# A change to a kernel

A Trainium2 kernel in raw Bass for eight cores. Each change is traced through the code before it is run; then its result is given, and at the end why.

## The inputs

From the reference program:

~~~python
D_MODEL = 1024
BATCH = 8
SEQ = 4096
DEPTH = 1
HEAD_DIM = 64
HEADS_PER_GROUP = 4
DILATION_PATTERNS = ((128, 1), (512, 4), (2048, 16))
N_ATTN_GROUPS = len(DILATION_PATTERNS)
N_ATTN_HEADS = N_ATTN_GROUPS * HEADS_PER_GROUP
ATTN_WIDTH = N_ATTN_HEADS * HEAD_DIM
ATTN_OUT_WIDTH = HEADS_PER_GROUP * HEAD_DIM
N_BUCKETS = 32
MAX_DISTANCE = 2048
SSM_WIDTH = D_MODEL // 2
SSM_GROUP = 16
SSM_GROUPS = SSM_WIDTH // SSM_GROUP
SSM_STATE = 64
DT_MIN = 1e-3
DT_MAX = 1e-1
D_FF = 4 * D_MODEL
ALPHA = (2.0 * DEPTH) ** 0.25
BETA = (8.0 * DEPTH) ** -0.25
LN_EPS = 1e-5
NEG_INF = -1e30
IN_WIDTH = 3 * ATTN_WIDTH + SSM_WIDTH + 2 * D_MODEL
SPLITS = (ATTN_WIDTH, 2 * ATTN_WIDTH, 3 * ATTN_WIDTH, 3 * ATTN_WIDTH + SSM_WIDTH)
kernel_name = "hybrid_s5_dilated_attn_gated_deepnorm"
def setup_inputs(seed: int = 0) -> dict:
    key = jax.random.key(seed)
    ks = jax.random.split(key, 24)
    nrm = jax.random.normal
    sd = D_MODEL ** -0.5
    x = nrm(ks[0], (BATCH, SEQ, D_MODEL), jnp.float32)
    w_in = jnp.concatenate([
        nrm(ks[1], (DEPTH, D_MODEL, 2 * ATTN_WIDTH)) * sd,
        nrm(ks[2], (DEPTH, D_MODEL, ATTN_WIDTH)) * (BETA * sd),
        nrm(ks[3], (DEPTH, D_MODEL, SSM_WIDTH)) * sd,
        nrm(ks[4], (DEPTH, D_MODEL, 2 * D_MODEL)) * sd,
    ], axis=-1)
    b_gate = 0.02 * nrm(ks[5], (DEPTH, 2 * D_MODEL))
    lambda_re = -0.5 + 0.01 * nrm(ks[6], (DEPTH, SSM_GROUPS, SSM_STATE))
    lambda_im = jnp.broadcast_to(math.pi * jnp.arange(SSM_STATE, dtype=jnp.float32),
                                 (DEPTH, SSM_GROUPS, SSM_STATE)) + 0.0
    log_dt = jax.random.uniform(ks[7], (DEPTH, SSM_GROUPS), jnp.float32,
                                math.log(DT_MIN), math.log(DT_MAX))
    bs = (2.0 * SSM_GROUP) ** -0.5
    ssm_b_re = nrm(ks[8], (DEPTH, SSM_GROUPS, SSM_STATE, SSM_GROUP)) * bs
    ssm_b_im = nrm(ks[9], (DEPTH, SSM_GROUPS, SSM_STATE, SSM_GROUP)) * bs
    ssm_c_re = nrm(ks[10], (DEPTH, SSM_GROUPS, SSM_GROUP, SSM_STATE)) * 0.5
    ssm_c_im = nrm(ks[11], (DEPTH, SSM_GROUPS, SSM_GROUP, SSM_STATE)) * 0.5
    ssm_d = nrm(ks[12], (DEPTH, SSM_GROUPS, SSM_GROUP))
    w_glu = nrm(ks[13], (DEPTH, SSM_WIDTH, 2 * SSM_WIDTH)) * SSM_WIDTH ** -0.5
    w_ssm_proj = nrm(ks[14], (DEPTH, SSM_WIDTH, D_MODEL)) * SSM_WIDTH ** -0.5
    rel_bias = 0.1 * nrm(ks[15], (N_BUCKETS, N_ATTN_HEADS))
    w_attn_proj = nrm(ks[16], (DEPTH, ATTN_OUT_WIDTH, D_MODEL)) * ATTN_OUT_WIDTH ** -0.5
    w_out = nrm(ks[17], (DEPTH, D_MODEL, D_MODEL)) * (BETA * sd)
    ln1_g = 1.0 + 0.02 * nrm(ks[18], (DEPTH, D_MODEL))
    ln1_b = 0.02 * nrm(ks[19], (DEPTH, D_MODEL))
    w_up = nrm(ks[20], (DEPTH, D_MODEL, D_FF)) * (BETA * sd)
    w_down = nrm(ks[21], (DEPTH, D_FF, D_MODEL)) * (BETA * D_FF ** -0.5)
    ln2_g = 1.0 + 0.02 * nrm(ks[22], (DEPTH, D_MODEL))
    ln2_b = 0.02 * nrm(ks[23], (DEPTH, D_MODEL))
    return {"x": x, "w_in": w_in, "b_gate": b_gate, "lambda_re": lambda_re,
            "lambda_im": lambda_im, "log_dt": log_dt, "ssm_b_re": ssm_b_re,
            "ssm_b_im": ssm_b_im, "ssm_c_re": ssm_c_re, "ssm_c_im": ssm_c_im,
            "ssm_d": ssm_d, "w_glu": w_glu, "w_ssm_proj": w_ssm_proj,
            "rel_bias": rel_bias, "w_attn_proj": w_attn_proj, "w_out": w_out,
            "ln1_g": ln1_g, "ln1_b": ln1_b, "w_up": w_up, "w_down": w_down,
            "ln2_g": ln2_g, "ln2_b": ln2_b}
~~~

## The kernel

This version passes the check below. Parts that the changes do not touch are left out, as marked.

~~~python
import math
from contextlib import ExitStack
import numpy as np
import concourse.bass as bass
import concourse.mybir as mybir
from concourse.bass_utils import run_bass_kernel_spmd
F32 = mybir.dt.float32
BF16 = mybir.dt.bfloat16
AF = mybir.ActivationFunctionType
ALU = mybir.AluOpType
D = 1024
L = 4096
NCORES = 8
DFF = 4096
INW = 4864
ALPHA = 2.0 ** 0.25
LN_EPS = 1e-5
NEG = -30000.0
TWO_PI = 6.283185
MAGIC = 12582912.0
DIL = (1, 4, 16)
KB = 1024
BASE = 16512
def _t5_bucket_np(dist):
    max_exact = 16
    d = np.maximum(dist, 1).astype(np.float32)
    large = max_exact + (np.log(d / np.float32(max_exact)) / np.float32(math.log(2048 / max_exact))
                         * np.float32(32 - max_exact)).astype(np.int32)
    large = np.minimum(large, 31)
    return np.where(dist < max_exact, dist, large)
def _layout(items):
    cols, off = {}, 0
    for name, n in items:
        cols[name] = (off, n)
        off += n
    return cols, off
SP_COLS, SP_N = _layout((("ident", 128), ("kvals", 16), ("sgn", 1), ("lamre", 32), ("lamim", 32), ("logdt", 32),
                         ("bgate", 16), ("iota", 512), ("maskM", 128)))
SP_EARLY = SP_COLS["iota"][0]
SB_COLS, SB_N = _layout((("drep", 32), ("b1", 512), ("b2raw", 512), ("c1raw", 512), ("c2", 512)))
def _put(a, cols, name, v):
    o, n = cols[name]
    a[:, o:o + n] = np.asarray(v, np.float32).reshape(128, n)
# ... lines 44 to 58 left out
def build_smalls_b(b_re, b_im, c_re, c_im, d_skip):
    a = np.zeros((128, SB_N), np.float32)
    _put(a, SB_COLS, "drep", np.repeat(d_skip.T, 8, axis=0))
    bre, bim = b_re.transpose(1, 0, 2), b_im.transpose(1, 0, 2)
    _put(a, SB_COLS, "b1", np.concatenate([bre, bim], 0))
    _put(a, SB_COLS, "b2raw", np.concatenate([bim, bre], 0))
    cre, cim = c_re.transpose(2, 0, 1), c_im.transpose(2, 0, 1)
    _put(a, SB_COLS, "c1raw", np.concatenate([cre, cim], 0))
    _put(a, SB_COLS, "c2", np.concatenate([cim, cre], 0))
    return a
ORDER = (1, 2, 0)
def build_bias_tables(rel_bias):
    out = np.full((6, 128, 2, 256), NEG, np.float32)
    j = np.arange(128)[:, None]
    a = np.arange(256)[None, :]
    rel = a - j
    valid = (rel >= 0) & (rel <= 128)
    for rho in range(6):
        hp, g = rho // 3, ORDER[rho % 3]
        idx = _t5_bucket_np(np.maximum(rel, 0) * DIL[g])
        for h in range(2):
            out[rho, :, h, :] = np.where(valid, rel_bias[idx, g * 4 + hp * 2 + h], np.float32(NEG))
    return out
KB = 1024
def build_program():
    nc = bass.Bass("TRN2", target_bir_lowering=False)
    es = ExitStack()
    def dram_in(name, shape):
        return nc.dram_tensor(name, list(shape), F32, kind="ExternalInput").ap()
    def sem(name):
        return es.enter_context(nc.semaphore(name))
    def sems(name, n):
        return [sem(f"{name}{i}") for i in range(n)]
    def sb(name, off, shape, dt=F32):
        n = int(np.prod(shape))
        h = nc.alloc_sbuf_tensor_at(name, [128, n], dt, offset=BASE + off)
        v = h[:, :]
        if len(shape) > 1:
            names = " ".join(f"a{i}" for i in range(len(shape)))
            v = v.rearrange(f"p ({names}) -> p {names}", **{f"a{i}": int(s) for i, s in enumerate(shape)})
        return v
# ... lines 100 to 104 left out
    smP_d = dram_in("smalls_p", [128, SP_N])
    smB_d = dram_in("smalls_b", [128, SB_N])
    w_glu_d = dram_in("w_glu", [128, 4, 1024])
    biasT_d = dram_in("bias_t", [6, 128, 2, 256])
# ... lines 109 to 114 left out
    out_d = nc.dram_tensor("out", [L, D], F32, kind="ExternalOutput").ap()
    xT_d = dram_in("xT", [8, 128, 8, 512])
    ud_d = nc.dram_tensor("u_scratch", [2, 512, 8, 256], BF16, kind="Internal").ap()
    yd_d = nc.dram_tensor("ssm_scratch", [4, 512, 8, 128], BF16, kind="Internal").ap()
    v_d = nc.dram_tensor("v_scratch", [3, 2, 128, 32, 192], BF16, kind="Internal").ap()
    qk_d = nc.dram_tensor("qk_scratch", [4, 2, 128, 4096], BF16, kind="Internal").ap()
    rec_d = nc.dram_tensor("rec_scratch", [8, 2, 1024], F32, kind="Internal").ap()
    h_d = nc.dram_tensor("h_scratch", [L, D], F32, kind="Internal").ap()
    hb_d = nc.dram_tensor("hb_scratch", [L, D], BF16, kind="Internal").ap()
    ps = es.enter_context(nc.psum_tensor("ps", [128, 4096], F32))
# ... lines 125 to 133 left out
    def sp_(name):
        o, n = SP_COLS[name]
        return smP[:, o:o + n]
# ... lines 137 to 143 left out
    SEQ = (2, 3, 4, 5, 0, 1)
    NU, NA = 176, 48
    def unit(n):
        if n < NA:
            b, i = n // 6, n % 6
            return ("u", b, i) if i < 4 else ("q", 0, b) if i == 4 else ("k", 0, b)
        k8, i = (n - NA) // 8, (n - NA) % 8
        if i in (0, 2, 4):
            return ("v", 3 * k8 + i // 2, 0)
        x = 5 * k8 + (0, 0, 0, 1, 0, 2, 3, 4)[i]
        return ("q" if x % 16 < 8 else "k", 1 + x // 16, x % 8)
    def evicted(n):
        q = unit(n)[0] == "q"
        return s_ed if q else s_ea, sum((unit(i)[0] == "q") == q for i in range(n + 1))
    def last_unit(kind, seq):
        return max(n for n in range(NU) if unit(n)[0] == kind and unit(n)[1] == seq)
    SLOTS = 18
    def slot_units(i):
        return [NA + j for j in range(128 * i // SLOTS, 128 * (i + 1) // SLOTS)]
# ... lines 163 to 166 left out
    wv = [sb(f"wv{i}", (203, 96)[i] * KB, [8, 256], BF16) for i in range(2)]
    UTs = [[sb(f"UTs{half}{m}", (70, 118)[half] * KB + m * 4 * KB, [8, 256], BF16) for m in range(4)] for half in range(2)]
    VSt = [sb(f"VSt{i}", 90 * KB + i * 3 * KB, [2, 4, 192], BF16) for i in range(2)]
    qk = [[sb(f"{'qk'[w]}T{i}", 102 * KB + i * 16 * KB + w * 8 * KB, [L], BF16) for w in range(2)] for i in range(2)]
    d_wu, d_xT, d_wqk, d_wv = sems("d_wu", 4), sems("d_xT", 8), sems("d_wqk", 2), sems("d_wv", 2)
    d_ust, d_vst = sem("d_ust"), sems("d_vst", 2)
    d_qst = [sems("d_qst", 2), sems("d_kst", 2)]
    s_un, s_ea, s_ed, s_one = sem("unit_matmul"), sem("unit_copied_act"), sem("unit_copied_dve"), sem("v_ones")
    def dil_of(rho):
        return DIL[ORDER[rho % 3]]
    def load_x(e, b):
        e.dma_start(out=xT[:, :, b * 512:(b + 1) * 512], in_=xT_d[b]).then_inc(d_xT[b], 16)
    def load_first(e):
        for m_ in range(4):
            if m_ < 2:
                k = slice(m_ * 4, m_ * 4 + 4)
                e.dma_start(out=xT[:, k, 0:512], in_=xT_d[0][:, k, :]).then_inc((d_wu, d_xT)[m_][0], 16)
            e.dma_start(out=wu[m_], in_=wu_d[m_]).then_inc(d_wu[m_], 16)
    def idle_work(e, count):
        for _ in range(count):
            e.matmul(bank[7], fill[:, 0:128], fill, start=True, stop=True)
    def project_first(e):
        e.wait_ge(s_fill, 1)
        idle_work(e, 32)
        for m_ in range(4):
            e.wait_ge(d_wu[m_], 16 if m_ else 32)
            for kc in range(8):
                if m_ == 0 and kc == 4:
                    idle_work(e, 8)
                    e.wait_ge(d_xT[0], 16)
                m = e.matmul(bank[m_], wu[m_][:, kc, :], xT[:, kc, 0:512], start=kc == 0, stop=kc == 7)
            m.then_inc(s_un, 1)
    def load_wqk(e, seq):
        e.dma_start(out=wqk[seq % 2], in_=wqk_d[seq]).then_inc(d_wqk[seq % 2], 16)
    def load_wv(e, gi):
        e.dma_start(out=wv[gi % 2], in_=wv_d[gi]).then_inc(d_wv[gi % 2], 16)
    def project(e, n):
        kind, a, blk = unit(n)
        bk = bank[n % 4]
        if n >= 4:
            e.wait_ge(*evicted(n - 4))
        if kind == "u":
            if blk == 0:
                e.wait_ge(d_xT[a], 16)
            for kc in range(8):
                m = e.matmul(bk, wu[blk][:, kc, :], xT[:, kc, a * 512:(a + 1) * 512], start=kc == 0, stop=kc == 7)
        elif kind == "v":
            d = DIL[ORDER[a // 16]]
            nblk = 32 // d
            xTd = xT.rearrange("p k (i a d) -> p k d i a", a=128, d=d)
            if a % 16 == 0:
                e.wait_ge(d_wv[a // 16 % 2], 16 * (a // 32 + 1))
            for j in range(2):
                t = 2 * (a % 16) + j
                for kc in range(8):
                    m = e.matmul(bk[:, j * 256:(j + 1) * 256], xTd[:, kc, t // nblk, t % nblk, :], wv[a // 16 % 2][:, kc, :],
                                 start=kc == 0, stop=kc == 7)
        else:
            w = "qk".index(kind)
            if w == 0 and blk == 0:
                e.wait_ge(d_wqk[a % 2], 16 * (a // 2 + 1))
            for kc in range(8):
                m = e.matmul(bk, wqk[a % 2][:, kc, w * 128:(w + 1) * 128], xT[:, kc, blk * 512:(blk + 1) * 512],
                             start=kc == 0, stop=kc == 7)
        m.then_inc(s_un, 1)
    def evict_u(e, n):
        b, m_ = unit(n)[1:]
        e.wait_ge(s_un, n + 1)
        c0 = b % 4 * 64
        e.copy(UTs[b // 4][m_][:, :, c0:c0 + 64], bank[n % 4].rearrange("p (c s) -> p s c", s=8)).then_inc(s_ea, 1)
    def qk_views(n):
        kind, seq, nt = unit(n)
        w = "qk".index(kind)
        d = dil_of(SEQ[seq])
        dst = qk[seq % 2][w].rearrange("p (r j) -> p r j", r=d)[:, :, nt * 512 // d:(nt + 1) * 512 // d]
        return dst, bank[n % 4].rearrange("p (j r) -> p r j", r=d)
    def evict_q(e, n):
        _, seq, nt = unit(n)
        if nt == 0 and seq >= 2:
            e.wait_ge(d_qst[0][seq % 2], 16 * (seq // 2))
        if nt == 0 and seq == 1:
            e.wait_ge(d_ust, 128)
        dst, src = qk_views(n)
        e.wait_ge(s_un, n + 1)
        e.tensor_scalar(dst, src, 0.125, None, ALU.mult).then_inc(s_ed, 1)
    def evict_k(e, n):
        _, seq, nt = unit(n)
        if nt == 0 and seq >= 2:
            e.wait_ge(d_qst[1][seq % 2], 16 * (seq // 2))
        if nt == 0 and seq == 1:
            e.wait_ge(d_ust, 128)
        dst, src = qk_views(n)
        e.wait_ge(s_un, n + 1)
        e.copy(dst, src).then_inc(s_ea, 1)
    def evict_v(e, n):
        y = unit(n)[1]
        w = y // 2
        if y == 0:
            e.wait_ge(s_one, 2)
        if y % 2 == 0 and w >= 2:
            e.wait_ge(d_vst[w % 2], 16 * (w // 2))
        e.wait_ge(s_un, n + 1)
        src = bank[n % 4].rearrange("p (t q b c) -> p t q b c", t=2, q=2, b=2)
        for hp in range(2):
            dst = VSt[w % 2][:, hp, y % 2 * 2:y % 2 * 2 + 2, :].rearrange("p t (b c) -> p t b c", b=3)[:, :, 0:3:2, :]
            m = e.copy(dst, src[:, :, hp])
        m.then_inc(s_ea, 1)
        if y % 2:
            e.wait_ge(*evicted(n))
            t0 = (w % 8) * 4
            e.dma_start(out=v_d[w // 8].rearrange("q p t c -> p q t c")[:, :, t0:t0 + 4, :], in_=VSt[w % 2]).then_inc(d_vst[w % 2], 16)
    MT, L1b, L2b, WS1T, WS2T = [[sb(f"{nm}{i}", (134, 70)[i] * KB + k * 4 * KB, [16, 128], BF16) for i in range(2)]
                                for k, nm in enumerate(("MT", "L1b", "L2b", "WS1T", "WS2T"))]
    R4 = 154 * KB
    smB = sb("smB", R4, [SB_N])
    argm, magp, magn, turns, fr, msf, c16, s16 = [sb(nm, R4 + SB_N * 4 + i * 2 * KB, [32, 16]) for i, nm in enumerate(
        ("argm", "magp", "magn", "turns", "fr", "msf", "c16", "s16"))]
    Pc, Ps, Nc, Ns, Xb, Yb = argm, magp, turns, magn, fr, msf
    GB = 4
    o4 = R4 + SB_N * 4 + 16 * KB
    outA = [sb(f"outA{i}", o4 + i * 2 * KB, [GB, 16, 8]) for i in range(2)]
    outB = [sb(f"outB{i}", o4 + 4 * KB + i * 2 * KB, [GB, 16, 8]) for i in range(2)]
    def sb_at(name):
        return R4 + SB_COLS[name][0] * 4
    AB1f = [sb(f"AB1f{i}", (o4 + 8 * KB, sb_at("b1"))[i], [GB, 16, 8]) for i in range(2)]
    L1f = [sb(f"L1f{i}", (o4 + 10 * KB, sb_at("b2raw"))[i], [GB, 16, 8]) for i in range(2)]
    WS1f = [sb(f"WS1f{i}", (o4 + 12 * KB, sb_at("c1raw"))[i], [GB, 16, 8], BF16) for i in range(2)]
    WS2f = [sb(f"WS2f{i}", (o4 + 14 * KB, R4 + SB_N * 4 + 12 * KB)[i], [GB, 16, 8], BF16) for i in range(2)]
    mtmp = [sb(f"mtmp{i}", (o4 + 8 * KB, sb_at("b1"))[i], [GB, 128]) for i in range(2)]
    dg = [sb(f"dg{i}", (98 + 2 * i) * KB, [GB, 128]) for i in range(2)]
    dt_, lrdt, th, den, t32a, t32b, kre, kim = [sb(nm, (o4 + 16 * KB if i < 6 else o0 + 1024) + i * 128, [32]) for i, nm in enumerate(
        ("dt", "lrdt", "th", "den", "t32a", "t32b", "kre", "kim"))]
    tx = sb("tx", o4, [32, 16])
    def sb_(name):
        o, n = SB_COLS[name]
        return smB[:, o:o + n]
    g16 = "p (g h) -> p g h"
    b1, b2raw = sb_("b1").rearrange(g16, g=32), sb_("b2raw").rearrange(g16, g=32)
    c1raw, c2 = sb_("c1raw").rearrange(g16, g=32), sb_("c2").rearrange(g16, g=32)
    b2, c1 = c16, s16
    d_smB = sem("d_smB")
    s_sv, s_sa = sem("setup_dve"), sem("setup_act")
    s_oa, s_ob, s_cb = sem("outer_dve"), sem("outer_pool"), sem("outer_joined")
    s_pw, s_mt, s_mm, s_ws, s_lb, s_dg = (sem("setup_pe"), sem("mt_masked"), sem("mt_done"), sem("ws_copied"),
                                          sem("l1_copied"), sem("skip_diag"))
    NGB = 32 // GB
    OUT = ((Nc, 0, Xb, Ns, 0, Yb), (Pc, 0, c1, Ps, 0, c2), (Ps, 0, c1, Pc, 0, c2),
           (Pc, 8, Xb, Ps, 8, Yb), (Ps, 8, Xb, Pc, 8, Yb))
    fl = "p g h s -> p g (h s)"
    rows = [bank[6 + k].bitcast(BF16) for k in range(2)]
    def outer_in(tab, k0, vec, g0):
        return (tab[:, g0:g0 + GB, None, k0:k0 + 8].to_broadcast([128, GB, 16, 8]),
                vec[:, g0:g0 + GB, :, None].to_broadcast([128, GB, 16, 8]))
    def of_groups(m, g0):
        return m[g0 // 16][:, g0 % 16:g0 % 16 + GB, :]
    def pe_matrices(e, gb):
        e.wait_ge(s_cb, 5 * gb + 2)
        if gb >= 2:
            e.wait_ge(s_mt, gb - 1)
        for g in range(GB):
            m = e.matmul(bank[4 + gb % 2][:, g * 128:(g + 1) * 128], AB1f[gb % 2][:, g].rearrange("p h s -> p (h s)"),
                         L1f[gb % 2][:, g].rearrange("p h s -> p (h s)"), start=True, stop=True)
        m.then_inc(s_pw, 1)
        for k, WSf in enumerate((WS1f, WS2f)):
            e.wait_ge(s_cb, 5 * gb + 4 + k)
            if gb:
                e.wait_ge(s_ws, 2 * gb - 1 + k)
            for j in range(GB):
                t = e.transpose(rows[k][:, j * 128:(j + 1) * 128], WSf[gb % 2][:, j].rearrange("p h s -> p (h s)"), identb)
            t.then_inc(s_pw, 1)
    def act_matrices(e, gb):
        g0 = gb * GB
        o_ = SB_COLS["drep"][0]
        e.wait_ge(s_cb, 5 * gb + 2)
        if g0 == 16:
            e.wait_ge(d_ust, 64)
        e.copy(of_groups(L1b, g0), L1f[gb % 2].rearrange(fl)).then_inc(s_lb, 1)
        if gb >= 2:
            e.wait_ge(s_mm, gb - 1)
        for j in range(GB):
            t = e.activation(dg[gb % 2][:, j, :], ident_f, AF.Copy, scale=smB[:, o_ + g0 + j:o_ + g0 + j + 1])
        t.then_inc(s_dg, 1)
    def act_rows(e, gb):
        for k, dst in enumerate((WS1T, WS2T)):
            e.wait_ge(s_pw, 3 * gb + 2 + k)
            e.copy(of_groups(dst, gb * GB), rows[k][:, 0:GB * 128].rearrange("p (j q) -> p j q", j=GB)).then_inc(s_ws, 1)
    def pool_matrices(e, gb):
        if gb == 0:
            e.wait_ge(s_sv, 35)
        for k in range(5 * gb, 5 * gb + 5):
            tab, k0, vec = OUT[k % 5][3:]
            if k >= 2:
                e.wait_ge(s_cb, k - 1)
            a, b = outer_in(tab, k0, vec, gb * GB)
            e.tensor_tensor(outB[k % 2], a, b, ALU.mult).then_inc(s_ob, 1)
    def act_poles(e):
        e.wait_ge(d_smP, 16)
        e.activation(e_dt, sp_("logdt"), AF.Exp).then_inc(s_prA, 1)
        e.activation(dt_, sp_("logdt"), AF.Exp).then_inc(s_sa, 1)
        e.wait_ge(s_prV, 2)
        e.activation(rp, e_a, AF.Exp, scale=8.0).then_inc(s_prA, 1)
        e.wait_ge(s_sv, 7)
        e.activation(magp, argm, AF.Exp).then_inc(s_sa, 1)
        e.activation(magn, argm, AF.Exp, scale=-1.0).then_inc(s_sa, 1)
        e.wait_ge(s_sv, 12)
        e.activation(s16, msf, AF.Sin, scale=-TWO_PI).then_inc(s_sa, 1)
        e.wait_ge(s_sv, 14)
        e.activation(c16, msf, AF.Sin, scale=-TWO_PI).then_inc(s_sa, 1)
    def dve_poles(e):
        lamre, lamim = sp_("lamre"), sp_("lamim")
        sgn = sp_("sgn")
        kvb = sp_("kvals")[:, None, :].to_broadcast([128, 32, 16])
        n = 0
        def chained(ins):
            nonlocal n
            ins.then_inc(s_sv, 1)
            n += 1
            e.wait_ge(s_sv, n)
        def bc(v):
            return v[:, :, None].to_broadcast([128, 32, 16])
        e.memset(fill, 1.0).then_inc(s_fill, 1)
        e.wait_ge(d_smP, 16)
        e.tensor_copy(identb, ident_f).then_inc(s_prV, 1)
        e.wait_ge(s_prA, 1)
        e.tensor_tensor(e_a, sp_("lamre"), e_dt, ALU.mult).then_inc(s_prV, 1)
        e.wait_ge(s_prA, 2)
        e.tensor_tensor(e_a, sp_("lamim"), e_dt, ALU.mult).then_inc(s_prV, 1)
        e.wait_ge(s_prV, 3)
        e.tensor_scalar(e_a, e_a, 8.0, 1.0 / (2.0 * math.pi), ALU.mult, ALU.mult).then_inc(s_prV, 1)
        e.wait_ge(s_prV, 4)
        e.tensor_scalar(e_b, e_a, MAGIC, -MAGIC, ALU.add, ALU.add).then_inc(s_prV, 1)
        e.wait_ge(s_prV, 5)
        e.tensor_tensor(e_b, e_a, e_b, ALU.subtract).then_inc(s_prV, 1)
        e.wait_ge(s_prV, 6)
        e.scalar_tensor_tensor(f8p, e_b, 0.0, e_b, ALU.is_lt, ALU.add).then_inc(s_prV, 1)
        e.wait_ge(s_sa, 1)
        chained(e.tensor_tensor(lrdt, lamre, dt_, ALU.mult))
        chained(e.tensor_tensor(th, lamim, dt_, ALU.mult))
        chained(e.tensor_tensor(t32a, lamre, lamre, ALU.mult))
        chained(e.tensor_tensor(t32b, lamim, lamim, ALU.mult))
        chained(e.tensor_tensor(den, t32a, t32b, ALU.add))
        chained(e.reciprocal(den, den))
        chained(e.tensor_tensor(argm, bc(lrdt), kvb, ALU.mult))
        chained(e.tensor_tensor(turns, bc(th), kvb, ALU.mult))
        chained(e.tensor_scalar(turns, turns, 1.0 / (2.0 * math.pi), None, ALU.mult))
        e.wait_ge(s_sa, 3)
        chained(e.tensor_scalar(argm, turns, MAGIC, -MAGIC, ALU.add, ALU.add))
        chained(e.tensor_tensor(fr, turns, argm, ALU.subtract))
        chained(e.scalar_tensor_tensor(msf, fr, 0.5, fr, ALU.is_gt, ALU.subtract))
        chained(e.tensor_scalar(turns, fr, 0.25, None, ALU.add))
        e.wait_ge(s_sa, 4)
        chained(e.scalar_tensor_tensor(msf, turns, 0.5, turns, ALU.is_gt, ALU.subtract))
        e.wait_ge(s_sa, 5)
        chained(e.tensor_tensor(Pc, magp, c16, ALU.mult))
        chained(e.tensor_tensor(Ps, magp, s16, ALU.mult))
        chained(e.tensor_tensor(Nc, magn, c16, ALU.mult))
        chained(e.tensor_tensor(Ns, magn, s16, ALU.mult))
        abre, abim = Pc[:, :, 0], Ps[:, :, 0]
        chained(e.tensor_scalar(t32a, abre, -1.0, None, ALU.add))
        chained(e.tensor_tensor(t32b, t32a, lamre, ALU.mult))
        chained(e.tensor_tensor(kre, abim, lamim, ALU.mult))
        chained(e.tensor_tensor(kre, kre, t32b, ALU.add))
        chained(e.tensor_tensor(kre, kre, den, ALU.mult))
        chained(e.tensor_tensor(t32b, t32a, lamim, ALU.mult))
        chained(e.tensor_tensor(kim, abim, lamre, ALU.mult))
        chained(e.tensor_tensor(kim, kim, t32b, ALU.subtract))
        chained(e.tensor_tensor(kim, kim, den, ALU.mult))
        e.wait_ge(d_smB, 32)
        chained(e.tensor_scalar(b2, b2raw, sgn, None, ALU.mult))
        chained(e.tensor_scalar(c1, c1raw, sgn, None, ALU.mult))
        chained(e.tensor_tensor(Xb, bc(kre), b1, ALU.mult))
        chained(e.tensor_tensor(tx, bc(kim), b2, ALU.mult))
        chained(e.tensor_tensor(Xb, Xb, tx, ALU.subtract))
        chained(e.tensor_tensor(Yb, bc(kre), b2, ALU.mult))
        chained(e.tensor_tensor(tx, bc(kim), b1, ALU.mult))
        chained(e.tensor_tensor(Yb, Yb, tx, ALU.add))
    def dve_matrices(e, gb):
        g0, k = gb * GB, gb * 5
        def outer(k):
            tab, k0, vec = OUT[k % 5][:3]
            a, b = outer_in(tab, k0, vec, g0)
            if k >= 2:
                e.wait_ge(s_cb, k - 1)
            e.tensor_tensor(outA[k % 2], a, b, ALU.mult).then_inc(s_oa, 1)
            e.wait_ge(s_oa, k + 1)
            e.wait_ge(s_ob, k + 1)
            return outA[k % 2], outB[k % 2]
        A, B = outer(k)
        if gb >= 2:
            e.wait_ge(s_mm, gb - 1)
        e.tensor_tensor(AB1f[gb % 2], A, B, ALU.add).then_inc(s_cb, 1)
        A, B = outer(k + 1)
        if gb >= 2:
            e.wait_ge(s_lb, gb - 1)
        e.tensor_tensor(L1f[gb % 2], A, B, ALU.subtract).then_inc(s_cb, 1)
        A, B = outer(k + 2)
        if g0 == 16:
            e.wait_ge(d_ust, 64)
        e.scalar_tensor_tensor(of_groups(L2b, g0), A.rearrange(fl), -1.0, B.rearrange(fl),
                               ALU.mult, ALU.subtract).then_inc(s_cb, 1)
        A, B = outer(k + 3)
        if gb >= 2:
            e.wait_ge(s_pw, 3 * (gb - 2) + 3)
        e.tensor_tensor(WS1f[gb % 2], A, B, ALU.subtract).then_inc(s_cb, 1)
        A, B = outer(k + 4)
        e.tensor_tensor(WS2f[gb % 2], A, B, ALU.add).then_inc(s_cb, 1)
    def dve_mask(e, gb):
        e.wait_ge(s_pw, 3 * gb + 1)
        e.tensor_tensor(mtmp[gb % 2], bank[4 + gb % 2].rearrange("p (g q) -> p g q", g=GB),
                        sp_("maskM")[:, None, :].to_broadcast([128, GB, 128]), ALU.mult).then_inc(s_mt, 1)
        e.wait_ge(s_mt, gb + 1)
        e.wait_ge(s_dg, gb + 1)
        e.tensor_tensor(of_groups(MT, gb * GB), mtmp[gb % 2], dg[gb % 2], ALU.add).then_inc(s_mm, 1)
    tA = sb("tA", R4, [512])
    tF = [sb(f"tF{i}", R4 + (2 + 2 * i) * KB, [512]) for i in range(2)]
    tcs = [sb(f"tcs{i}", R4 + (6 + 4 * i) * KB, [2, 512]) for i in range(4)]
    t1s, t2s = sb("t1s", R4 + 22 * KB, [512]), sb("t2s", R4 + 24 * KB, [512])
    wss = [sb(f"wss{i}", R4 + (26 + 2 * i) * KB, [512]) for i in range(2)]
    V1s = [sb(f"V1s{i}", R4 + 30 * KB + i * 1088, [520], BF16) for i in range(2)]
    V2s = [sb(f"V2s{i}", R4 + 30 * KB + 2176 + i * 1088, [520], BF16) for i in range(2)]
    Ug = [sb(f"Ug{i}", R4 + 35 * KB + i * KB, [512], BF16) for i in range(4)]
    yG = [sb(f"yG{i}", R4 + 39 * KB + i * KB, [512], BF16) for i in range(2)]
    iota = sp_("iota")
    d_ug, d_yg = sems("d_ug", 4), sems("d_yg", 2)
    s_tv, s_ta, s_tp = sem("tab_dve"), sem("tab_act"), sem("tab_pool")
    s_pz, s_sd, s_sp, s_py, s_ga, s_vz = (sem("chunk_in"), sem("scan_dve"), sem("scan_pool"), sem("chunk_out"),
                                          sem("gelu"), sem("v_zeroed"))
    def tab_dve(e, g):
        f = tF[g % 2]
        if g == 0:
            e.wait_ge(s_mm, NGB)
            e.wait_ge(s_ws, 2 * NGB)
        else:
            e.wait_ge(s_tv, 3 * g)
        e.tensor_scalar(tA, iota, f8p[:, g:g + 1], None, ALU.mult).then_inc(s_tv, 1)
        if g >= 2:
            e.wait_ge(s_ta, 3 * (g - 2) + 2)
        e.wait_ge(s_tv, 3 * g + 1)
        e.tensor_scalar(f, tA, MAGIC, -MAGIC, ALU.add, ALU.add).then_inc(s_tv, 1)
        e.wait_ge(s_tv, 3 * g + 2)
        e.tensor_tensor(f, tA, f, ALU.subtract).then_inc(s_tv, 1)
    def tab_act(e, g):
        cs, f = tcs[g % 4], tF[g % 2]
        e.wait_ge(s_tv, 3 * g + 3)
        if g >= 4:
            e.wait_ge(s_sp, 2 * (g - 3))
        e.activation(cs[:, 1, :], f, AF.Sin, scale=TWO_PI).then_inc(s_ta, 1)
        e.activation(cs[:, 0, :], f, AF.Sin, scale=TWO_PI / 2.0).then_inc(s_ta, 1)
        e.wait_ge(s_ta, 3 * g + 2)
        e.activation(cs[:, 0, :], cs[:, 0, :], AF.Square).then_inc(s_ta, 1)
    def tab_pool(e, g):
        e.wait_ge(s_ta, 3 * g + 3)
        e.tensor_scalar(tcs[g % 4][:, 0, :], tcs[g % 4][:, 0, :], -2.0, 1.0, ALU.mult, ALU.add).then_inc(s_tp, 1)
    def chunk_in(e, g):
        e.wait_ge(d_ug[g % 4], 16 * (g // 4 + 1))
        if g:
            e.wait_ge(s_sd, 4 * (g - 1) + 2)
        else:
            e.wait_ge(s_mm, NGB)
            e.wait_ge(s_ws, 2 * NGB)
        e.matmul(bank[4], WS1T[g // 16][:, g % 16, :], Ug[g % 4], start=True, stop=True)
        e.matmul(bank[5], WS2T[g // 16][:, g % 16, :], Ug[g % 4], start=True, stop=True).then_inc(s_pz, 1)
    def scan_dve(e, g):
        cs, ws = tcs[g % 4], wss[g % 2]
        e.wait_ge(s_pz, g + 1)
        e.wait_ge(s_tp, g + 1)
        if g:
            e.wait_ge(s_sd, 4 * g)
        e.tensor_tensor(t1s, bank[4], cs[:, 0, :], ALU.mult).then_inc(s_sd, 1)
        e.tensor_tensor(t2s, bank[5], cs[:, 1, :], ALU.mult).then_inc(s_sd, 1)
        e.wait_ge(s_sd, 4 * g + 2)
        e.tensor_tensor(t1s, t1s, t2s, ALU.add).then_inc(s_sd, 1)
        e.wait_ge(s_sd, 4 * g + 3)
        if g >= 2:
            e.wait_ge(s_sp, 2 * (g - 1))
        e.tensor_tensor_scan(ws, rp[:, g:g + 1].to_broadcast([128, 512]), t1s, 0.0, ALU.mult, ALU.add).then_inc(s_sd, 1)
    def scan_pool(e, g):
        cs, ws = tcs[g % 4], wss[g % 2]
        e.wait_ge(s_sd, 4 * (g + 1))
        e.wait_ge(s_tp, g + 1)
        if g >= 2:
            e.wait_ge(s_py, g - 1)
        e.tensor_tensor(V1s[g % 2][:, 8:520], ws, cs[:, 0, :], ALU.mult).then_inc(s_sp, 1)
        e.tensor_tensor(V2s[g % 2][:, 8:520], ws, cs[:, 1, :], ALU.mult).then_inc(s_sp, 1)
    def chunk_out(e, g):
        bk, gg = bank[6 + g % 2], g % 16
        if g == 0:
            e.wait_ge(s_vz, 4)
        if g >= 2:
            e.wait_ge(s_ga, g - 1)
        e.matmul(bk, MT[g // 16][:, gg, :], Ug[g % 4], start=True, stop=False)
        e.wait_ge(s_sp, 2 * (g + 1))
        e.matmul(bk, L1b[g // 16][:, gg, :], V1s[g % 2][:, 7:519], start=False, stop=False)
        e.matmul(bk, L2b[g // 16][:, gg, :], V2s[g % 2][:, 7:519], start=False, stop=True).then_inc(s_py, 1)
    def gelu(e, g):
        e.wait_ge(s_py, g + 1)
        if g >= 2:
            e.wait_ge(d_yg[g % 2], 16 * (g // 2))
        e.activation(yG[g % 2], bank[6 + g % 2], AF.Gelu_apprx_tanh).then_inc(s_ga, 1)
    def store_y(e, g):
        e.wait_ge(s_ga, g + 1)
        e.dma_start(out=yd_d[:, g * 16:(g + 1) * 16].rearrange("q h t c -> (h t) q c"),
                    in_=yG[g % 2].rearrange("p (q c) -> p q c", q=4)).then_inc(d_yg[g % 2], 16)
    def pe_first(e):
        project_first(e)
        idle_work(e, 8)
        for b in range(8):
# ... lines 574 to 579 left out
        for i in range(SLOTS):
            js = slot_units(i)
            a, c = 2 * (i - 1), 2 * (i - 2)
            for h in range(2):
# ... lines 584 to 587 left out
                if i == 0:
                    pe_matrices(e, NGB - 2 + h)
                if 0 <= c < 32:
                    chunk_out(e, c + h)
                for n in js[4 * h + 2:4 * h + 4]:
                    project(e, n)
    def evict_act(e, n):
        kind = unit(n)[0]
        if kind == "u":
            evict_u(e, n)
        elif kind == "k":
            evict_k(e, n)
        elif kind == "v":
            evict_v(e, n)
    def act_first(e):
        act_poles(e)
        for b in range(8):
            for n in range(6 * b, 6 * b + 6):
                evict_act(e, n)
                if b >= 2 and n == 6 * b + 3:
                    act_rows(e, b - 2)
            act_matrices(e, b)
        for i in range(SLOTS):
            js = slot_units(i)
            c = 2 * (i - 2)
            for n in js[0:2]:
                evict_act(e, n)
            if i == 0:
                act_rows(e, NGB - 2)
            for n in js[2:4]:
                evict_act(e, n)
            if i == 0:
                for n in js[4:6]:
                    evict_act(e, n)
                act_rows(e, NGB - 1)
            if i < 16:
                tab_act(e, 2 * i)
                tab_act(e, 2 * i + 1)
            if i:
                for n in js[4:6]:
                    evict_act(e, n)
            if 0 <= c < 32:
                gelu(e, c)
                gelu(e, c + 1)
                store_y(e, c)
                store_y(e, c + 1)
            for n in js[6:]:
                evict_act(e, n)
    def dve_first(e):
        dve_poles(e)
        for b in range(8):
            evict_q(e, 6 * b + 4)
            if b >= 2:
                dve_mask(e, b - 2)
            dve_matrices(e, b)
        for i in range(SLOTS):
            js = slot_units(i)
            a = 2 * (i - 1)
            if 0 <= a < 32:
                scan_dve(e, a)
            for n in js[0:2]:
                if unit(n)[0] == "q":
                    evict_q(e, n)
            if i == 0:
                dve_mask(e, NGB - 2)
                for n in js[2:6]:
                    if unit(n)[0] == "q":
                        evict_q(e, n)
                dve_mask(e, NGB - 1)
            if i < 16:
                tab_dve(e, 2 * i)
                tab_dve(e, 2 * i + 1)
            for n in js[2:4] if i else ():
                if unit(n)[0] == "q":
                    evict_q(e, n)
            if 0 <= a < 32:
                scan_dve(e, a + 1)
            for n in js[4 if i else 6:]:
                if unit(n)[0] == "q":
                    evict_q(e, n)
    def pool_first(e):
        load_first(e)
        load_wqk(e, 0)
        for b in range(1, 8):
            load_x(e, b)
        load_wqk(e, 1)
        load_wv(e, 0)
        for gb in range(NGB):
            pool_matrices(e, gb)
        e.wait_ge(s_un, NA)
        for v in VSt:
            e.memset(v[:, :, :, 64:128], 1.0).then_inc(s_one, 1)
        load_wqk(e, 2)
        for i in range(SLOTS):
            a = 2 * (i - 1)
            if i == 1:
                e.wait_ge(s_mm, NGB)
                load_wv(e, 1)
                for v in V1s + V2s:
                    e.memset(v[:, 0:8], 0.0).then_inc(s_vz, 1)
            if 0 <= a < 32:
                scan_pool(e, a)
            if i < 16:
                tab_pool(e, 2 * i)
            if 0 <= a < 32:
                scan_pool(e, a + 1)
            if i < 16:
                tab_pool(e, 2 * i + 1)
            for seq in range(3, 6):
                if last_unit("k", seq - 2) in slot_units(i):
                    e.wait_ge(s_un, last_unit("k", seq - 2) + 1)
                    load_wqk(e, seq)
            if last_unit("k", 4) in slot_units(i):
                e.wait_ge(s_un, last_unit("k", 4) + 1)
                for rho in range(4):
                    load_bias(e, rho)
            if last_v(0) in slot_units(i):
                e.wait_ge(s_un, last_v(0) + 1)
                load_wv(e, 2)
    def last_v(gi):
        return last_unit("v", 16 * gi + 15)
    def sp_first(e):
        def store_u(half):
            e.wait_ge(*evicted(6 * (4 * half + 3) + 3))
            for m in range(4):
                e.dma_start(out=ud_d[half, m * 128:(m + 1) * 128], in_=UTs[half][m]).then_inc(d_ust, 16)
        def load_ug(g):
            if g >= 4:
                e.wait_ge(s_py, g - 3)
            e.dma_start(out=Ug[g % 4].rearrange("p (f c) -> p f c", f=2),
                        in_=ud_d[:, g * 16:(g + 1) * 16].rearrange("f h s c -> (h s) f c")).then_inc(d_ug[g % 4], 16)
        def store_qk(seq, w):
            e.wait_ge(*evicted(last_unit("qk"[w], seq)))
            e.dma_start(out=qk_d[seq, w], in_=qk[seq % 2][w]).then_inc(d_qst[w][seq % 2], 16)
        e.dma_start(out=smP[:, 0:SP_EARLY], in_=smP_d[:, 0:SP_EARLY]).then_inc(d_smP, 16)
        e.wait_ge(d_wu[1], 16)
        e.dma_start(out=smB, in_=smB_d).then_inc(d_smB, 16)
        e.dma_start(out=smP[:, SP_EARLY:], in_=smP_d[:, SP_EARLY:]).then_inc(d_smB, 16)
        store_u(0)
        store_u(1)
        store_qk(0, 0)
        store_qk(0, 1)
        e.wait_ge(d_ust, 128)
        e.wait_ge(s_tv, 1)
        for g in range(4):
            load_ug(g)
        for i in range(SLOTS):
            c = 2 * (i - 2)
            if 0 <= c < 28:
                load_ug(c + 4)
                load_ug(c + 5)
            for seq in range(1, 4):
                for w in range(2):
                    if last_unit("qk"[w], seq) in slot_units(i):
                        store_qk(seq, w)
    acc = [sb(f"acc{i}", (6 + 32 * i) * KB, [2, L]) for i in range(2)]
    VV = [sb(f"VV{i}", (134 + i * 12) * KB, [32, 192], BF16) for i in range(2)]
    PT = [sb(f"PT{i}", (158 + i * 2) * KB, [2, 512], BF16) for i in range(4)]
    Rb = [sb(f"Rb{i}", (174 + i * 4) * KB, [1024]) for i in range(2)]
    dcp = [sb(f"dcp{i}", 194 * KB + i * 256, [64]) for i in range(8)]
    bb = [sb(f"bias{i}", (195, 196, 197, 198, 197, 198)[i] * KB, [2, 256], BF16) for i in range(6)]
    yat = [sb(f"yat{i}", (199, 102)[i] * KB, [L], BF16) for i in range(2)]
    YT = [sb(f"YT{q}", (166, 6, 14, 22)[q] * KB, [4, 8, 128], BF16) for q in range(4)]
    d_bias, d_qkr, d_vr, d_YT = sems("d_bias", 6), sems("d_qkr", 2), sems("d_vr", 2), sems("d_YT", 4)
    d_dcp, d_rec, d_Rb = sems("d_dcp", 8), sems("d_rec", 2), sems("d_Rb", 2)
    s_sc, s_ex, s_pv, s_acc = sem("scores"), sem("exp"), sem("pv"), sem("acc_dve")
    s_rcp, s_nrm = sem("den_recip"), sem("att_normed")
    def load_bias(e, rho):
        e.dma_start(out=bb[rho], in_=biasT_d[rho]).then_inc(d_bias[rho], 16)
    def cols(rho, s):
        nblk = 32 // dil_of(rho)
        return 384 if (2 * s + 1) % nblk == nblk - 1 else 512
    def score_part(e, rho, s):
        nblk = 32 // dil_of(rho)
        G = rho * 16 + s
        if s == 0:
            e.wait_ge(d_bias[rho], 16)
            if rho < 2:
                e.wait_ge(*evicted(last_unit("q", 4 + rho)))
                e.wait_ge(*evicted(last_unit("k", 4 + rho)))
            else:
                e.wait_ge(d_qkr[rho % 2], 32 * (rho // 2))
        if G >= 3:
            e.wait_ge(s_ex, G - 2)
        elif G == 0:
            for n in range(NU - 4, NU):
                e.wait_ge(*evicted(n))
        S = bank[G % 3 * 2:G % 3 * 2 + 2]
        qT, kT = qk[rho % 2]
        for h in range(2):
            if cols(rho, s) == 512:
                e.matmul(S[h], identb, bb[rho][:, h, None, :].to_broadcast([128, 2, 256]), start=True, stop=False)
            else:
                e.matmul(S[h][:, 0:256], identb, bb[rho][:, h, :], start=True, stop=False)
                e.matmul(S[h][:, 256:384], identb, bb[rho][:, h, 0:128], start=False, stop=False)
        for j in range(2):
            t = 2 * s + j
            nq = 128 if t % nblk == nblk - 1 else 256
            for h in range(2):
                hs = slice(h * 64, (h + 1) * 64)
                m = e.matmul(S[h][:, j * 256:j * 256 + nq], kT[hs, t * 128:(t + 1) * 128],
                             qT[hs, t * 128:t * 128 + nq], start=False, stop=j == 1)
        m.then_inc(s_sc, 1)
    def pv_part(e, rho, s):
        nblk = 32 // dil_of(rho)
        G = rho * 16 + s
        if s == 0:
            e.wait_ge(d_vr[rho % 2], 16 * (rho // 2 + 1))
        e.wait_ge(s_ex, G + 1)
        if G >= 2:
            e.wait_ge(s_acc, G - 1)
        bk = bank[6 + G % 2].rearrange("p (h j a) -> p h j a", h=2, j=2)
        vv = VV[rho % 2]
        for j in range(2):
            t = 2 * s + j
            for h in range(2):
                if t % nblk:
                    prev = PT[G % 4][:, h, 128:256] if j else PT[(G - 1) % 4][:, h, 384:512]
                    e.matmul(bk[:, h, j, :], vv[:, t - 1, h * 64:h * 64 + 128], prev, start=True, stop=False)
                m = e.matmul(bk[:, h, j, :], vv[:, t, h * 64:h * 64 + 128], PT[G % 4][:, h, j * 256:j * 256 + 128],
                             start=t % nblk == 0, stop=True)
        m.then_inc(s_pv, 1)
    def pe_att(e):
        e.wait_ge(s_prV, 1)
        score_part(e, 0, 0)
        score_part(e, 0, 1)
        for G in range(96):
            if G < 94:
                score_part(e, (G + 2) // 16, (G + 2) % 16)
            pv_part(e, G // 16, G % 16)
    def act_att(e):
        for G in range(96):
            e.wait_ge(s_sc, G + 1)
            if G >= 3:
                e.wait_ge(s_pv, G - 2)
            n = cols(G // 16, G % 16)
            S = ps[:, G % 3 * 1024:G % 3 * 1024 + 1024].rearrange("p (h c) -> p h c", h=2)
            e.activation(PT[G % 4][:, :, 0:n], S[:, :, 0:n], AF.Exp).then_inc(s_ex, 1)
            if G in (15, 31, 47, 63):
                load_qk(e, G // 16 + 2)
            if G in (19, 35, 51, 67):
                load_v(e, G // 16 + 1)
    def acc_part(e, rho, s):
        d = dil_of(rho)
        nblk = 32 // d
        G = rho * 16 + s
        r, i = (2 * s) // nblk, (2 * s) % nblk
        accd = acc[rho // 3].rearrange("p c (i a d) -> p c d i a", a=128, d=d)[:, :, r, i:i + 2, :]
        src = bank[6 + G % 2].rearrange("p (h j a) -> p h j a", h=2, j=2)
        if s == 0 and rho % 3:
            e.wait_ge(s_acc, 16 * rho)
        e.wait_ge(s_pv, G + 1)
        if rho % 3 == 0:
            e.tensor_copy(accd, src).then_inc(s_acc, 1)
        else:
            e.tensor_tensor(accd, accd, src, ALU.add).then_inc(s_acc, 1)
    def acc_of_piece(n):
        return n // 4 * 48 + 32 + 4 * (n % 4 + 1)
    def recip_piece(e, n):
        e.wait_ge(d_dcp[n], 32)
        e.reciprocal(dcp[n][0:32, :], dcp[n][0:32, :]).then_inc(s_rcp, 1)
    def norm_piece(e, n):
        a = acc[n // 4]
        ps_ = slice(n % 4 * 1024, (n % 4 + 1) * 1024)
        e.wait_ge(d_Rb[n % 2], 32 * (n // 2 + 1))
        e.wait_ge(s_acc, acc_of_piece(n))
        y = yat[n // 4]
        e.tensor_tensor(y[0:64, ps_], a[0:64, 0, ps_], Rb[n % 2][0:64], ALU.mult).then_inc(s_nrm, 1)
        e.tensor_tensor(y[64:128, ps_], a[64:128, 1, ps_], Rb[n % 2][64:128], ALU.mult).then_inc(s_nrm, 1)
    RECIP, NORM = (54, 55, 56, 57, 91, 95), (72, 73, 84, 85)
    def dve_att(e):
        for G in range(96):
            if G in RECIP:
                recip_piece(e, RECIP.index(G))
            if G in NORM:
                norm_piece(e, NORM.index(G))
            acc_part(e, G // 16, G % 16)
# ... lines 865 to 885 left out
    def den_out(e, n):
        ps_ = slice(n % 4 * 1024, (n % 4 + 1) * 1024)
        e.wait_ge(s_acc, acc_of_piece(n))
        for h, row in enumerate((acc[n // 4][64:65, 0, ps_], acc[n // 4][0:1, 1, ps_])):
            e.dma_start(out=dcp[n][h * 16:(h + 1) * 16, :], in_=row.rearrange("o (p c) -> o p c", p=16)).then_inc(d_dcp[n], 16)
    def rec_store(e, n):
        e.wait_ge(s_rcp, n + 1)
        e.dma_start(out=rec_d[n].rearrange("h (p c) -> (h p) c", p=16), in_=dcp[n][0:32, :]).then_inc(d_rec[n % 2], 16)
    def rec_load(e, n):
        e.wait_ge(d_rec[n % 2], 16 * (n // 2 + 1))
        if n >= 2:
            e.wait_ge(s_nrm, 2 * (n - 1))
        for h in range(2):
            e.dma_start(out=Rb[n % 2][h * 64:(h + 1) * 64, :], in_=rec_d[n, h:h + 1, :].to_broadcast([64, 1024])).then_inc(d_Rb[n % 2], 16)
    def load_v(e, rho):
        gi, hp = rho % 3, rho // 3
        if rho == 0:
            e.wait_ge(s_py, 16)
        elif rho == 1:
            e.wait_ge(s_ta, 96)
        else:
            e.wait_ge(s_pv, 16 * (rho - 1))
        for i in range(2):
            e.wait_ge(d_vst[i], 64 * (gi + 1))
        e.dma_start(out=VV[rho % 2], in_=v_d[gi, hp]).then_inc(d_vr[rho % 2], 16)
    def load_qk(e, rho):
        e.wait_ge(s_sc, 16 * (rho - 1))
        for w in range(2):
            e.wait_ge(d_qst[w][rho % 2], 16 * (rho // 2))
            e.dma_start(out=qk[rho % 2][w], in_=qk_d[rho - 2, w]).then_inc(d_qkr[rho % 2], 16)
# ... lines 916 to 941 left out
    def load_YT(e, q):
        e.dma_start(out=YT[q], in_=yd_d[q].rearrange("(k p) t c -> p k t c", p=128)).then_inc(d_YT[q], 16)
# ... lines 944 to 974 left out
    NB = 8
    def gate_piece(e, q):
        e.dma_start(out=wgt[q], in_=wgt_d[q]).then_inc(d_wgt[q], 16)
    def load_xT(e, b):
        e.dma_start(out=xTb[b % 2], in_=xT_d[b]).then_inc(d_xTb[b % 2], 16)
    def load_up(e, p):
        e.dma_start(out=wup[p], in_=wup_d[p]).then_inc(d_wup[p], 16)
    def load_down(e, p):
        e.dma_start(out=wdn[p], in_=wdn_d[p]).then_inc(d_wdn[p], 16)
# ... lines 984 to 1031 left out
    def load_hT(e, b):
        e.dma_start_transpose(out=hT[b % 2], in_=hb_d[b * 512:(b + 1) * 512, :]).then_inc(d_hT[b % 2], 16)
    def pe_mix(e):
# ... lines 1035 to 1052 left out
        for b in range(NB):
            e.wait_ge(d_xTb[b % 2], 16 * (b // 2 + 1))
            for m_ in range(8):
                Q = b * 8 + m_
# ... lines 1057 to 1096 left out
    def cast(e, n):
        e.wait_ge(s_ap, 2 * (n + 1))
        if n >= 2:
            e.wait_ge(d_hb[n % 2], 16 * (n // 2))
        e.copy(hbf[n % 2], xh[n % 4]).then_inc(s_hc, 1)
    def sqrt_block(e, b):
        e.wait_ge(s_st, 12 * (b + 1))
        if b:
            e.wait_ge(s_ap, 8 * b)
        e.activation(rstd, mv[:, :, 1], AF.Sqrt, bias=LN_EPS).then_inc(s_sq, 1)
    def act_mix(e):
        def glu(b):
            for q in range(4 * b, 4 * b + 4):
                e.wait_ge(s_pg, 2 * q + 1)
                if q >= 2:
                    e.wait_ge(s_gl, q - 1)
                e.activation(sgs[q % 2], bank[(q % 4) * 2 + 1], AF.Sigmoid).then_inc(s_ag, 1)
        glu(0)
        for b in range(NB):
            for m_ in range(8):
                Q = b * 8 + m_
# ... lines 1118 to 1132 left out
    def first_half(e, n):
        e.wait_ge(s_dd, 2 * (n - 32) + 1)
        e.wait_ge(s_ap, 2 * (n - 3))
        e.bn_stats(st6[:, n % 4, 0:6], xh[n % 4][:, 0:512]).then_inc(s_st, 1)
    def stats(e, n, half_done=False):
        t = n % 4
        e.wait_ge(s_do, 2 * n + 2) if n < 32 else e.wait_ge(s_dd, n - 27 if n < 36 else 2 * (n - 32) + 2)
        if n >= 4:
            e.wait_ge(s_ap, 2 * (n - 3))
        if not half_done:
            e.bn_stats(st6[:, t, 0:6], xh[t][:, 0:512]).then_inc(s_st, 1)
        e.bn_stats(st6[:, t, 6:12], xh[t][:, 512:1024]).then_inc(s_st, 1)
        e.wait_ge(s_st, 3 * n + 2)
        e.bn_aggr(mv[:, t, :], st6[:, t, :]).then_inc(s_st, 1)
# ... lines 1147 to 1164 left out
    def dve_mix(e):
        def glu(b):
            for q in range(4 * b, 4 * b + 4):
                m_ = q % 4
                e.wait_ge(s_ag, q + 1)
                e.wait_ge(s_pg, 2 * q + 2)
                e.tensor_tensor(Y2b[:, m_, :], bank[m_ * 2], sgs[q % 2], ALU.mult).then_inc(s_gl, 1)
# ... lines 1172 to 1175 left out
        for b in range(NB):
            for m_ in range(8):
                Q = b * 8 + m_
# ... lines 1179 to 1206 left out
    def pool_mlp(e):
        e.wait_ge(s_po, 64)
        e.wait_ge(s_dm, 192)
        for p in range(7):
            load_down(e, p)
        e.wait_ge(d_hb[0], 256)
        e.wait_ge(d_hb[1], 256)
        load_down(e, 7)
# ... lines 1215 to 1238 left out
    def down_order(b):
        return [(t, oh) for oh in range(2) for t in range(4)] if b == 0 else [(t, oh) for t in range(4) for oh in range(2)]
# ... lines 1241 to 1307 left out
        def _(e):
            pe_first(e)
            pe_att(e)
            pe_mix(e)
            pe_mlp(e)
        @block.scalar
        def _(e):
            act_first(e)
            act_att(e)
            act_mix(e)
            act_mlp(e)
        @block.vector
        def _(e):
            dve_first(e)
            dve_att(e)
            dve_mix(e)
            dve_mlp(e)
        @block.gpsimd
        def _(e):
            pool_first(e)
            pool_att(e)
            pool_mix(e)
            pool_mlp(e)
        @block.sync
        def _(e):
            sp_first(e)
            sp_att(e)
            sp_mix(e)
            sp_mlp(e)
# ... lines 1337 to 1346 left out
    def runs(w, cols):
        return ones(w[:, cols].reshape(w.shape[0] // 128, 128, -1).transpose(1, 0, 2))
    def span(c, n):
        return slice(c, c + n)
# ... lines 1351 to 1371 left out
_CACHE = {}
def kernel(**inputs):
    in_maps = make_in_maps(inputs)
    if "nc" not in _CACHE:
        _CACHE["nc"] = build_program()
    nc = _CACHE["nc"]
    res = run_bass_kernel_spmd(nc, in_maps, core_ids=list(range(NCORES)))
    return np.stack([np.asarray(r["out"], np.float32) for r in res.results], 0)
~~~

## The check

Each version is built for the chip and then run in the instruction-level simulator with its race detector on. The run must end, and the outputs must be finite and agree with the reference within bounds. A version can fail by a data race, a semaphore race, a deadlock, NaN or inf, wrong values, a read of memory that it has not written, or a refusal by the build. The simulator fills memory that was never written with NaN and refuses most reads of bytes that still belong to an earlier tile.

## Change 1, to the kernel above

~~~diff
--- before.py
+++ after.py
@@ -284,14 +284,14 @@
     Pc, Ps, Nc, Ns, Xb, Yb = argm, magp, turns, magn, fr, msf
     GB = 4
     o4 = R4 + SB_N * 4 + 16 * KB
-    outA = [sb(f"outA{i}", o4 + i * 2 * KB, [GB, 16, 8]) for i in range(2)]
+    outA = [sb(f"outA{i}", o4 + (0, 2, 14)[i] * KB, [GB, 16, 8]) for i in range(3)]
     outB = [sb(f"outB{i}", o4 + 4 * KB + i * 2 * KB, [GB, 16, 8]) for i in range(2)]
     def sb_at(name):
         return R4 + SB_COLS[name][0] * 4
     AB1f = [sb(f"AB1f{i}", (o4 + 8 * KB, sb_at("b1"))[i], [GB, 16, 8]) for i in range(2)]
     L1f = [sb(f"L1f{i}", (o4 + 10 * KB, sb_at("b2raw"))[i], [GB, 16, 8]) for i in range(2)]
     WS1f = [sb(f"WS1f{i}", (o4 + 12 * KB, sb_at("c1raw"))[i], [GB, 16, 8], BF16) for i in range(2)]
-    WS2f = [sb(f"WS2f{i}", (o4 + 14 * KB, R4 + SB_N * 4 + 12 * KB)[i], [GB, 16, 8], BF16) for i in range(2)]
+    WS2f = [sb(f"WS2f{i}", (o4 + 13 * KB, R4 + SB_N * 4 + 12 * KB)[i], [GB, 16, 8], BF16) for i in range(2)]
     mtmp = [sb(f"mtmp{i}", (o4 + 8 * KB, sb_at("b1"))[i], [GB, 128]) for i in range(2)]
     dg = [sb(f"dg{i}", (98 + 2 * i) * KB, [GB, 128]) for i in range(2)]
     dt_, lrdt, th, den, t32a, t32b, kre, kim = [sb(nm, (o4 + 16 * KB if i < 6 else o0 + 1024) + i * 128, [32]) for i, nm in enumerate(
@@ -442,15 +442,20 @@
         chained(e.tensor_tensor(Yb, Yb, tx, ALU.add))
     def dve_matrices(e, gb):
         g0, k = gb * GB, gb * 5
+        def product(k):
+            if k < 5 * NGB:
+                tab, k0, vec = OUT[k % 5][:3]
+                a, b = outer_in(tab, k0, vec, k // 5 * GB)
+                if k >= 3:
+                    e.wait_ge(s_cb, k - 2)
+                e.tensor_tensor(outA[k % 3], a, b, ALU.mult).then_inc(s_oa, 1)
         def outer(k):
-            tab, k0, vec = OUT[k % 5][:3]
-            a, b = outer_in(tab, k0, vec, g0)
-            if k >= 2:
-                e.wait_ge(s_cb, k - 1)
-            e.tensor_tensor(outA[k % 2], a, b, ALU.mult).then_inc(s_oa, 1)
+            product(k + 1)
             e.wait_ge(s_oa, k + 1)
             e.wait_ge(s_ob, k + 1)
-            return outA[k % 2], outB[k % 2]
+            return outA[k % 3], outB[k % 2]
+        if gb == 0:
+            product(0)
         A, B = outer(k)
         if gb >= 2:
             e.wait_ge(s_mm, gb - 1)
@@ -720,7 +725,7 @@
             e.wait_ge(*evicted(last_unit("qk"[w], seq)))
             e.dma_start(out=qk_d[seq, w], in_=qk[seq % 2][w]).then_inc(d_qst[w][seq % 2], 16)
         e.dma_start(out=smP[:, 0:SP_EARLY], in_=smP_d[:, 0:SP_EARLY]).then_inc(d_smP, 16)
-        e.wait_ge(d_wu[1], 16)
+        e.wait_ge(d_wu[0], 32)
         e.dma_start(out=smB, in_=smB_d).then_inc(d_smB, 16)
         e.dma_start(out=smP[:, SP_EARLY:], in_=smP_d[:, SP_EARLY:]).then_inc(d_smB, 16)
         store_u(0)
@@ -728,9 +733,12 @@
         store_qk(0, 0)
         store_qk(0, 1)
         e.wait_ge(d_ust, 128)
+        e.wait_ge(s_pw, 3 * (NGB - 2) + 3)
+        e.wait_ge(s_lb, NGB - 1)
+        for g in range(3):
+            load_ug(g)
         e.wait_ge(s_tv, 1)
-        for g in range(4):
-            load_ug(g)
+        load_ug(3)
         for i in range(SLOTS):
             c = 2 * (i - 2)
             if 0 <= c < 28:
~~~

### Trace

1. The hunks in order.
 - `outA` grows from two to three buffers at o4 + 0, 2 and 14 KB. `WS2f[0]` moves from o4 + 14 KB to o4 + 13 KB.
 - `dve_matrices` gains `product(k)`, issued one step ahead. It touches `outA[k % 3]`, `s_oa` and `s_cb`, and the first product is issued at gb 0.
 - `sp_first` waits for `d_wu[0]` at 32 instead of `d_wu[1]` at 16 before the `smB` load.
 - `sp_first` loads `Ug[0..2]` after `s_pw` >= 21 and `s_lb` >= 7 (NGB = 8). Only `Ug[3]` is left behind `s_tv` >= 1.

2. Addresses are taken relative to R4. SB_N = 32 + 4·512 = 2080 floats, 8320 bytes, so o4 = 8320 + 16384 = 24704.
 - `outA0` is 24704..26752 and `outA1` is 26752..28800. `outB` is 28800..32896.
 - `AB1f0` and `mtmp0` are 32896..34944. `L1f0` is 34944..36992.
 - `WS1f0` (512 bf16, 1 KB) is 36992..38016. The new `WS2f0` is 38016..39040.
 - `outA2` is 39040..41088. `dt_` and its neighbours start at o4 + 16 KB = 41088.
 The two moved buffers overlap none of the others listed here: `outA2` ends exactly where `dt_` begins. No total grows, because the last byte of the setup region is unchanged.

3. `tx` shares `outA0`. Could `product(0)` write it too early? The last chained instruction, `Yb = Yb + tx`, is the 35th, and `chained` waits for `s_sv` 35 on the same queue before `product(0)` is issued. The same waits cover the reads of `Nc` and `Xb`.

4. The product pipeline, first trips.
 - gb 0: `product(0)` writes `outA0`. `outer(0)` issues `product(1)` into `outA1`, then waits for `s_oa` 1 and `s_ob` 1. Combine 0 reads `outA0` and raises `s_cb` to 1.
 - `outer(1)` issues `product(2)` into `outA2` with no wait, which is that buffer's first use. Combine 1 reads `outA1`.
 - `outer(2)` issues `product(3)`, which waits for `s_cb` 1. It overwrites `outA0`, whose reader was combine 0, so the count is exact.
 In general `product(k+1)` overwrites what combine k−2 read and waits for `s_cb` k−1, which that combine raises. The threshold is neither short nor unreachable, since combine k−2 is already issued on the same queue.

5. Middle trip, gb 3, k = 19. `product(20)` writes `outA[2]` after `s_cb` 18. The previous holder is product 17, read by combine 17, which raises `s_cb` to 18. It takes groups `k // 5 * GB` = 16..19 and `OUT[0]`, matching the use in gb 4, where `outer(20)` returns `outA[20 % 3]` = `outA[2]`. Table index and group offset agree across the batch boundary.
 Last trip, k = 39: `product(40)` fails `k < 5 * NGB` and issues nothing. `s_oa` ends at 40, and `outer(39)` waits for 40, supplied by `product(39)`.

6. Does running ahead let a wrong increment satisfy `s_oa` >= k+1? All increments of `s_oa` come from the Vector queue, which the Trainium skill's tensor engine page calls strict FIFO. The value k+1 is therefore reached by product k, and product k+1 only carries it to k+2. The read after write on one engine is covered by this semaphore wait, which the Trainium skill's VectorE page says is needed. Combine k writes `AB1f`, `L1f`, `L2b`, `WS1f` or `WS2f`, none of which product k+1 touches or reads.

7. Does an early product read a table that has been overwritten? Its inputs are `Nc`, `Pc`, `Ps`, `Xb` and `c1` (s16). `AB1f1`, `L1f1` and `WS1f1` lie over b1, b2raw and c1raw, and `WS2f1` lies over c16 (b2). None of these is an input in `OUT`. `c2`, read by Pool, occupies 6272..8320 and is not overlaid in this phase.

8. Pool still waits for `s_cb` k−1 before writing `outB[k % 2]`. `outer(k)` needs `s_ob` k+1, Pool's step k needs `s_cb` k−1, and that combine comes earlier on the Vector queue. Product k+1 needs the same `s_cb` k−1. The dependences point only backwards, so no cycle forms.

9. The `d_wu[0]` wait. `load_first` increments it twice, once with the first half of `xT` (m_ = 0) and once with `wu[0]`, giving 32. The threshold is the full total, so partial DMA counts cannot meet it. Both DMAs are issued by Pool with nothing before them. `smB` and the late `smP` columns have no earlier reader in printed code, and their users still wait for `d_smB` 32. The change moves timing only.

10. The early `Ug` loads. `Ug0` is 35840..36864, `Ug1` 36864..37888, `Ug2` 37888..38912 and `Ug3` 38912..39936.
 - `Ug0` lies over `L1f0`. `Ug1` lies over `L1f0` and `WS1f0`. `Ug2` lies over `WS1f0` and `WS2f0`.
 - `outA2` starts at 39040, beyond `Ug2`, so products still in flight in gb 7 do not reach the first three.
 The index-0 buffers are last used at gb 6, because gb 7 uses index 1. `pe_matrices(6)` raises `s_pw` to 19 after the `L1f0` matmuls, 20 after the `WS1f0` transposes and 21 after those of `WS2f0`. The wait is 3·6+3 = 21. ACT's copy of `L1f0` at gb 6 raises `s_lb` to 7, and the wait is 7. All readers are covered. The writers precede them through `s_cb`.

11. Does `mtmp0`, still written by `dve_mask(6)` after `s_pw` 19, reach `Ug0`? It ends at 34944, below 35840. The `V1s`/`V2s` buffers end at 35072, also below. The `dt_` group begins at 41088, above `Ug2`.

12. `Ug3` overlaps `WS2f0` and `outA2`. The last product in `outA2` is 38, read by combine 38. `s_tv` 1 follows `s_ws` 16, which follows `s_pw` 24, which follows `s_cb` 40. That orders combine 38 before the load. `yG0` (39936..40960) and `yG1` also overlap `outA2`. Gelu follows `s_py`, which follows `chunk_in` with the same `s_ws` wait.

13. Can SP's new waits block something? `pe_matrices(6)` runs in slot i = 0. The following `s_tv` 1 wait already needs `s_mm` 8, which lies later in the same chain. The stores before these waits are unchanged, so `d_qst` and `d_ust` are still raised. The source `ud_d` is complete at `d_ust` 128. `chunk_in` waits for each `d_ug[g % 4]` at `16 * (g // 4 + 1)`, which is 16 for the first four loads, with one load in flight per semaphore.

14. Left-out lines 137..143 and 163..166 place `wu`, `wqk`, `xT` and others. The changed bytes all lie in 35840..41088 of R4, where the setup and chunk buffers already lived, so no verdict leans on them. The operands keep their types and engines, so no new legality question arises.

15. Weighing: no fault was found. The riskiest new access is the DMA into `Ug[2]` while gb 7 is still being built. It is closed by `e.wait_ge(s_pw, 3 * (NGB - 2) + 3)` and by `outA2` starting 128 bytes above its end. The product running ahead is closed by `e.wait_ge(s_cb, k - 2)`. The forecast is that the version passes.

Verdict before the run: it passes the check (chance of passing: 93 in 100).

### Result

The version passed the check. It also gave the right result on a Trainium2 chip.

## Why change 1 passed

A near version failed with a data race:

~~~text
RaceCondition: Single-core race (core 0)
WRITE(Ug3_140) without proper synchronization with prior op READ(outA2_98) which is DVE instruction #142, but this WRITE is only synchronized with DVE instructions through #132. The current op is SDMA packets on HWDGE queue of SP (qSPDynamicHW) engines 0,1,2,3,4,5,6,7,8,9,10,11,12,13,14,15 (#16 on engine 0).
Prior Instruction I-14024 : DVE TensorTensor out=[dt.bfloat16@WS1f1_106_set:[[512, 128], [1, 512]]] in=[dt.float32@outA2_98_set:[[512, 128], [1, 512]], dt.float32@outB0_99_set:[[512, 128], [1, 512]]] op=AluOpType.subtract  update:S[outer_joined]++1
[cut]
~~~

From that version to this one:

~~~diff
--- before.py
+++ after.py
@@ -736,6 +736,8 @@
         e.wait_ge(s_pw, 3 * (NGB - 2) + 3)
         e.wait_ge(s_lb, NGB - 1)
-        for g in range(4):
+        for g in range(3):
             load_ug(g)
+        e.wait_ge(s_tv, 1)
+        load_ug(3)
         for i in range(SLOTS):
             c = 2 * (i - 2)
~~~

The tightest place is `Ug3`, loaded by an SP DMA at R4 + 38912..39936. The moved `outA2` occupies R4 + 39040..41088, so the two share 896 bytes. The last product in that buffer is number 38 (38 % 3 = 2). Its combine is the subtract into `WS1f[1]`.

The near version issued all four loads after only `s_pw` >= 21 and `s_lb` >= 7. Those thresholds cover `pe_matrices(6)`, which waits for `s_cb` 35, that is, combine 34. Nothing orders combine 38. The message names exactly this pair: WRITE `Ug3` against READ `outA2`, by a subtract writing `WS1f1`.

In this version `load_ug(3)` follows `e.wait_ge(s_tv, 1)`. That increment comes from `tab_dve(0)`, after `s_mm` 8 and `s_ws` 16. The latter needs `s_pw` 24, which needs `s_cb` 40. `Ug[0..2]` end at 38912, 128 bytes below `outA2`. They touch only `L1f0`, `WS1f0` and `WS2f0`, whose last readers, at gb 6, are covered by 21 and 7.

The product running ahead is kept right by `e.wait_ge(s_cb, k - 2)`. The rule, from the code and the message, is that a DMA write must follow the last engine read of each byte.

The trace in hindsight. The forecast was right. Step 12 decided it, with step 10 for the first three loads.

Two steps have a false statement. Step 11 puts the end of `V1s`/`V2s` at 35072. The last buffer starts at 33984 and holds 520 bf16 values, 1040 bytes, so it ends at 35024. This is harmless, since both figures are below 35840. Step 14 says "The changed bytes all lie in 35840..41088 of R4". The moved `smB` load writes R4 + 0..8320, the run-ahead products also write `outA0` and `outA1` at 24704..28800, and the late `smP` columns lie at an address not printed. So step 9's "moves timing only" leaned partly on left-out placements. The passing result settles that doubt for this check, and the chip run gave the right values.

To carry over. When a buffer is moved and some DMA loads are hoisted above a wait, compare each load's byte range with the moved buffer and find its last read; hoist only the loads whose overlapped readers the earlier waits cover.
